# A change to a kernel

A Trainium2 kernel in Tile. Each change is traced through the code before it is run; then its result is given, and at the end why.

## The inputs

From the reference program:

~~~python
D_MODEL = 1024
BATCH = 1
SEQ = 512
DEPTH = 2
HEAD_DIM = 64
ROPE_THETA = 10000.0
NORM_EPS = 1e-6
D_FF = 4 * D_MODEL
Q_BLOCK = 128
A_HEADS = D_MODEL // (2 * HEAD_DIM)
IDX_HEADS = 4
DSA_TOPK = 256
B_HEADS = D_MODEL // (2 * HEAD_DIM)
B_KV_GROUPS = 2
CMP_BLOCK = 32
CMP_STRIDE = 16
CMP_HIDDEN = 256
SLC_BLOCK = 64
SLC_TOPN = 16
WINDOW = 512
C_HEADS = D_MODEL // (2 * HEAD_DIM)
EVEN_SPLITS = (A_HEADS * HEAD_DIM, HEAD_DIM, HEAD_DIM, IDX_HEADS * HEAD_DIM, HEAD_DIM, IDX_HEADS, B_HEADS * HEAD_DIM, 6 * B_KV_GROUPS * HEAD_DIM, 3 * B_HEADS)
EVEN_IN = sum(EVEN_SPLITS)
EVEN_MIX = (A_HEADS + B_HEADS) * HEAD_DIM
ODD_MIX = C_HEADS * 2 * HEAD_DIM
ODD_IN = 3 * ODD_MIX
kernel_name = 'hybrid_dsa_nsa_diffattn_trunk'
_drawn_inputs = setup_inputs
def setup_inputs(seed: int = 0) -> dict:
    key = jax.random.key(seed)
    ks = jax.random.split(key, 16)
    ne = (DEPTH + 1) // 2
    no = DEPTH // 2
    def nrm(k, shape, fan_in):
        return jax.random.normal(k, shape, jnp.float32) * (fan_in ** -0.5)
    def gain(k, shape):
        return 1.0 + 0.05 * jax.random.normal(k, shape, jnp.float32)
    return {
        'x': jax.random.normal(ks[0], (BATCH, SEQ, D_MODEL), jnp.float32),
        'mix_norm_g': gain(ks[1], (DEPTH, D_MODEL)),
        'mlp_norm_g': gain(ks[2], (DEPTH, D_MODEL)),
        'even_w_in': nrm(ks[3], (ne, D_MODEL, EVEN_IN), D_MODEL),
        'even_cmp_pe': 0.02 * jax.random.normal(ks[4], (ne, 2, CMP_BLOCK, HEAD_DIM), jnp.float32),
        'even_cmp_w1': nrm(ks[5], (ne, 2, CMP_BLOCK * HEAD_DIM, CMP_HIDDEN), CMP_BLOCK * HEAD_DIM),
        'even_cmp_w2': nrm(ks[6], (ne, 2, CMP_HIDDEN, HEAD_DIM), CMP_HIDDEN),
        'even_w_out': nrm(ks[7], (ne, EVEN_MIX, D_MODEL), EVEN_MIX),
        'odd_w_in': nrm(ks[8], (no, D_MODEL, ODD_IN), D_MODEL),
        'odd_lambda': 0.1 * jax.random.normal(ks[9], (no, 4, HEAD_DIM), jnp.float32),
        'odd_subln_g': gain(ks[10], (no, 2 * HEAD_DIM)),
        'odd_w_out': nrm(ks[11], (no, ODD_MIX, D_MODEL), ODD_MIX),
        'mlp_w_up': nrm(ks[12], (DEPTH, D_MODEL, D_FF), D_MODEL),
        'mlp_w_down': nrm(ks[13], (DEPTH, D_FF, D_MODEL), D_FF),
        'final_norm_g': gain(ks[14], (D_MODEL,)),
    }
def setup_inputs(seed=0):
    import zlib
    import numpy as np
    out = dict(_drawn_inputs(seed))
    spreads = {}
    factors = {'even_cmp_pe': 8.0, 'odd_lambda': 8.0}
    for name, (base, spread) in spreads.items():
        noise = np.random.default_rng([zlib.crc32(name.encode()), seed]).standard_normal(out[name].shape)
        drawn = base * np.exp(spread * noise) if base else spread * noise
        out[name] = jnp.asarray(drawn.astype(out[name].dtype))
    for name, factor in factors.items():
        out[name] = (out[name] * factor).astype(out[name].dtype)
    return out
~~~

## The kernel

This version passes the check below. Parts that the changes do not touch are left out, as marked.

~~~python
import math
from contextlib import ExitStack
import concourse.bass as bass
import concourse.tile as tile
from concourse import mybir
from concourse._compat import with_exitstack
from concourse.masks import make_identity
F32 = mybir.dt.float32
F32R = mybir.dt.float32r
BF = mybir.dt.bfloat16
AF = mybir.ActivationFunctionType
OP = mybir.AluOpType
AX = mybir.AxisListType
T, D, FF = 512, 1024, 4096
NT, ND = 4, 8
EPS = 1e-6
BIG = 1.0e30
LAMBDA_INIT = 0.8 - 0.6 * math.exp(-0.3)
# ... lines 19 to 74 stand in the diff
        split(wh, wl, raw, eng)
        return wh, wl
    def mm3(o, ah, al, bh, bl, start, stop):
        nc.tensor.matmul(o, ah, bh, start=start, stop=False)
        nc.tensor.matmul(o, ah, bl, start=False, stop=False)
        nc.tensor.matmul(o, al, bh, start=False, stop=stop)
    def rstd_of(src):
        ss = small.tile([128, NT, 2], F32, name="ss")
        for c in range(2):
            for t in range(NT):
                junk = small.tile([128, 512], BF, name="junk", bufs=1)
                nc.scalar.activation(junk, src[:, t, c * 512:(c + 1) * 512], AF.Square,
                                     accum_out=ss[:, t, c:c + 1])
        v = small.tile([128, NT], F32, name="v")
        nc.vector.tensor_tensor(v, ss[:, :, 0], ss[:, :, 1], op=OP.add)
        nc.vector.tensor_scalar(v, v, 1.0 / D, EPS, op0=OP.mult, op1=OP.add)
        ln = small.tile([128, NT], F32, name="ln")
        nc.scalar.activation(ln, v, AF.Ln)
        r0 = small.tile([128, NT], F32, name="r0")
# ... lines 94 to 97 left out
        nc.vector.tensor_scalar(q, q, -0.5, 1.5, op0=OP.mult, op1=OP.add)
        r = small.tile([128, NT], F32, name="r")
        nc.vector.tensor_tensor(r, r0, q, op=OP.mult)
        return r
    def xtiles():
        return [xpool.tile([128, 2, T], F32R, name="x4", tag="x4") for _ in range(8)]
    def xsl(xt, lo, c, sl=slice(None)):
        return xt[2 * (c // 2) + lo][:, c % 2, sl]
    def trans_in(g0):
        xt = xtiles()
        for c in range(ND):
            ps = bank()
            for t in range(NT):
                nc.tensor.transpose(ps[:, t * 128:(t + 1) * 128], h[:, t, c * 128:(c + 1) * 128], ident)
            g = gcol[:, g0 + c:g0 + c + 1]
            xh, xl = xsl(xt, 0, c), xsl(xt, 1, c)
            nc.scalar.activation(xh, ps, AF.Copy, scale=g)
# ... lines 115 to 121 stand in the diff
                kk = 2 * kb + k
                for t in range(NT):
                    s = slice(t * 128, (t + 1) * 128)
                    mm3(o[t][:, :n], xsl(xt, 0, k0 + kk, s), xsl(xt, 1, k0 + kk, s), wh[:, k], wl[:, k],
                        kk == 0, kk == nk - 1)
        return o
    def out_proj(xt, k0, nk, W, eng=None):
        for c in range(2):
            o = gemm_tok(xt, k0, nk, W, c * 512, 512, eng)
# ... lines 131 to 138 stand in the diff
        with tc.tile_pool(name=f"mlp{layer}", bufs=2) as mp:
            for half in range(2):
# ... lines 141 to 147 stand in the diff
                            kk = 2 * kb + k
                            for f in range(4):
                                s = slice(f * 128, (f + 1) * 128)
                                mm3(o[f], wh[:, k, s], wl[:, k, s], xsl(xt, 0, kk), xsl(xt, 1, kk),
                                    kk == 0, kk == ND - 1)
                    uh = mp.tile([128, 4, T], F32R, name="uh", bufs=4)
                    ul = mp.tile([128, 4, T], F32R, name="ul", bufs=4)
                    for f in range(4):
                        ru = mp.tile([128, T], F32, name="ru")
                        nc.scalar.activation(ru, o[f], AF.Relu)
                        v = mp.tile([128, T], F32, name="vu")
                        nc.vector.tensor_tensor(v, o[f], ru, op=OP.mult)
# ... lines 160 to 166 stand in the diff
                            kk = 2 * kb + k
                            uh, ul = us[kk // 4]
                            for t in range(NT):
                                s = slice(t * 128, (t + 1) * 128)
                                mm3(o[t], uh[:, kk % 4, s], ul[:, kk % 4, s], wh[:, k], wl[:, k],
                                    kk == 0, kk == 15)
                    for t in range(NT):
                        hs = h[:, t, c * 512:(c + 1) * 512]
                        nc.vector.scalar_tensor_tensor(hs, o[t], r2[:, t:t + 1], hs, op0=OP.mult, op1=OP.add)
    def tables(r):
        tq = small.tile([128, 2, NT, 2, 32], F32, name="tq", bufs=1)
        tk = small.tile([128, 2, NT, 2, 32], F32, name="tk", bufs=1)
        for t in range(NT):
            rt = r[:, t:t + 1]
            nc.vector.tensor_scalar(tk[:, 0, t], cs[:, 0, t, None, :].to_broadcast([128, 2, 32]), rt, None,
                                    op0=OP.mult)
            nc.vector.tensor_scalar(tk[:, 1, t, 0], cs[:, 1, t], rt, -1.0, op0=OP.mult, op1=OP.mult)
            nc.vector.tensor_scalar(tk[:, 1, t, 1], cs[:, 1, t], rt, None, op0=OP.mult)
        nc.vector.tensor_scalar(tq, tk, -0.125, None, op0=OP.mult)
        return tq, tk
# ... lines 187 to 194 stand in the diff
        for s in range(2):
            nc.vector.tensor_tensor(t2[:, :, s * 32:(s + 1) * 32], v[:, :, 1 - s],
# ... lines 197 to 229 stand in the diff
        tq, tk = tables(r)
# ... lines 231 to 291 stand in the diff
                nc.gpsimd.memset(xc[c][64:, :, T - 16:].bitcast(F32), 0.0)
            o = gemm_tok(xt, 0, ND, w_in0, 1476, 512, nc.gpsimd)
            for t in range(NT):
                ro = rope(tp, o[t], 8, tk, t)
                put_k(tp, ro[:, 4:6], ks, t)
                for g in range(2):
                    put_v(o[t][:, 384 + g * 64:448 + g * 64], t, vb[g], 0)
                for c in range(2):
                    xab = t2([128, 2, 2, 64], name="xab")
                    pc = pet[:, c][:, None].to_broadcast([128, 2, 2, 64])
                    if c == 0:
                        nc.vector.tensor_tensor(xab, ro[:, 0:2, None, :].to_broadcast([128, 2, 2, 64]), pc, op=OP.add)
                    else:
                        for a in range(2):
                            nc.vector.scalar_tensor_tensor(
                                xab[:, :, a], o[t][:, 128:256].rearrange("p (g d) -> p g d", g=2), r[:, t:t + 1],
                                pet[:, c, a][:, None, :].to_broadcast([128, 2, 64]), op0=OP.mult, op1=OP.add)
                    cst = t2([128, 2, 2, 128], F32R, name="cst")
                    split(cst[:, 0].rearrange("p g e -> p (g e)"), cst[:, 1].rearrange("p g e -> p (g e)"),
                          xab.rearrange("p g a d -> p (g a d)"))
                    ps = bank(F32R)
                    for i in range(4):
                        nc.tensor.transpose(ps[:, tsl(i)], cst[:, i // 2, i % 2], ident_r)
                    pv = ps.rearrange("p (i q) -> p i q", i=4).bitcast(F32)
                    nc.scalar.copy(xc[c][:64, :, tsl(t)], pv[:64])
                    if t == 0:
                        nc.scalar.copy(xc[c][64:, :, 0:112], pv[64:, :, 16:])
                    else:
                        nc.scalar.copy(xc[c][64:, :, t * 128 - 16:t * 128 + 112], pv[64:])
            o = gemm_tok(xt, 0, ND, w_in0, 1988, 280, nc.gpsimd)
            for t in range(NT):
                ro = rope(tp, o[t], 2, tk, t)
                put_k(tp, ro, kw, t)
                for g in range(2):
                    put_v(o[t][:, 128 + g * 64:192 + g * 64], t, vb[g], 1)
                sg = small.tile([128, 24], F32, name="sg")
                nc.vector.tensor_scalar(sg, o[t][:, 256:280], r[:, t:t + 1], None, op0=OP.mult)
                nc.scalar.activation(sg, sg, AF.Exp, scale=-1.0)
                nc.vector.tensor_scalar(sg, sg, 1.0, None, op0=OP.add)
                nc.vector.reciprocal(gate[:, t].rearrange("p g j b -> p (g j b)"), sg)
            qb = [q4(), q4()]
            o = gemm_tok(xt, 0, ND, w_in0, 964, 512, nc.gpsimd)
# ... lines 334 to 345 stand in the diff
                    wl = wpool.tile([128, 4, 256], F32R, name="wl", tag="wl")
                    split(wh, wl, raw, nc.gpsimd)
                    for k in range(4):
                        l = lb * 4 + k
                        xv = xc[c].rearrange("p (a g) t -> p a (g t)", a=2)
                        sl = slice(l, 2 * T, 16)
                        mm3(ps[:64, :256], xv[:, 0, sl], xv[:, 1, sl], wh[:, k], wl[:, k], l == 0, l == 15)
                y = ps[:64, :256]
                u = t2([128, 256], name="gu")
                nc.scalar.activation(u[:64], y, AF.Square)
                nc.vector.tensor_scalar(u[:64], u[:64], 0.044715, 1.0, op0=OP.mult, op1=OP.add)
                nc.vector.tensor_tensor(u[:64], u[:64], y, op=OP.mult)
                e = t2([128, 256], name="ge")
                nc.scalar.activation(e[:64], u[:64], AF.Exp, scale=-GELU_C)
# ... lines 360 to 375 stand in the diff
                else:
# ... lines 377 to 397 stand in the diff
                sm = small.tile([128, 4], F32, name="sm", bufs=6)
                P = []
                for b in range(4 // hb):
                    s = bank()
# ... lines 402 to 411 stand in the diff
                                             accum_out=sm[:, j:j + 1])
                        P.append(e[:, i])
                rs = small.tile([128, 4], F32, name="rs", bufs=6)
                nc.vector.tensor_scalar(rs, sm, 1e-30, None, op0=OP.max)
                nc.vector.reciprocal(rs, rs)
                if gt is not None:
                    nc.vector.tensor_tensor(rs, rs, gt, op=OP.mult)
# ... lines 419 to 441 stand in the diff
                e = t2([128, 4, 32], name="ec")
                nc.vector.tensor_tensor(e, sv, nm[:, :, None].to_broadcast([128, 4, 32]), op=OP.subtract)
                nc.scalar.activation(e, e, AF.Exp, scale=-1.0)
                rs = small.tile([128, 4], F32, name="rs", bufs=6)
                nc.vector.tensor_reduce(rs, e, axis=AX.X, op=OP.add)
                nc.vector.tensor_scalar(rs, rs, 1e-30, None, op0=OP.max)
                nc.vector.reciprocal(rs, rs)
                nc.vector.tensor_tensor(rs, rs, gate[:, qt, g, :, 0], op=OP.mult)
                nc.vector.tensor_tensor(e, e, rs[:, :, None].to_broadcast([128, 4, 32]), op=OP.mult)
                pst = t2([128, 4, 3, 32], F32R, name="pst")
# ... lines 452 to 471 stand in the diff
                n = (t + 1) * 128
                sc = score[t]
                for _ in range(16):
                    m8 = small.tile([128, 8], F32, name="m8")
                    nc.vector.max(m8, sc)
                    nc.vector.match_replace(sc, m8, sc, -3.4e38)
                bias[t] = ep.tile([128, n], BF, name=f"bias{t}")
                nc.vector.tensor_scalar(bias[t], sc, -3.2e38, BIG, op0=OP.is_gt, op1=OP.mult)
            qa = [q4(), q4()]
            o = gemm_tok(xt, 0, ND, w_in0, 0, 512, nc.gpsimd)
# ... lines 482 to 505 stand in the diff
            nc.gpsimd.dma_start(lamb, lam[None].to_broadcast([128, 4, 64]))
            lt = op.tile([128, 2, 64], F32, name="lt")
            nc.vector.tensor_tensor(lt, lamb[:, 0::2], lamb[:, 1::2], op=OP.mult)
            ls = op.tile([128, 2], F32, name="ls")
            nc.vector.tensor_reduce(ls, lt, axis=AX.X, op=OP.add)
            nc.scalar.activation(ls, ls, AF.Exp)
            nlam = op.tile([128, 1], F32, name="nlam")
            nc.vector.tensor_tensor(nlam, ls[:, 1:2], ls[:, 0:1], op=OP.subtract)
            nc.vector.tensor_scalar(nlam, nlam, -LAMBDA_INIT, None, op0=OP.add)
# ... lines 515 to 517 left out
            ones = op.tile([128, 128], F32, name="ones")
            nc.vector.memset(ones, 1.0)
# ... lines 520 to 537 stand in the diff
                    nc.scalar.activation(vh[:, t], o[t], AF.Copy, scale=r[:, t:t + 1])
                    nc.vector.scalar_tensor_tensor(vl[:, t], o[t], r[:, t:t + 1], vh[:, t].bitcast(F32), op0=OP.mult,
                                                   op1=OP.subtract)
                return q, k, vh, vl
            def head(j, q, k, vh, vl, oh, ol):
# ... lines 543 to 549 stand in the diff
                    for b in range(2 // hb):
                        s = bank()
# ... lines 552 to 562 stand in the diff
                                                 scale=-1.0, accum_out=sm[:, c:c + 1])
                            es.append(e[:, i])
                    rs = small.tile([128, 2], F32, name="rs", bufs=6)
                    nc.vector.tensor_scalar(rs, sm, 1e-30, None, op0=OP.max)
                    nc.vector.reciprocal(rs, rs)
                    nc.vector.tensor_tensor(rs[:, 1:2], rs[:, 1:2], nlam, op=OP.mult)
# ... lines 569 to 586 stand in the diff
                nc.tensor.matmul(pss, ones_r, sh, start=True, stop=False)
# ... lines 588 to 594 stand in the diff
            ot = xtiles()
            for j in range(4):
                head(j, *p, xsl(ot, 0, j), xsl(ot, 1, j))
            p = project(1)
            for j in range(4):
                head(j, *p, xsl(ot, 0, 4 + j), xsl(ot, 1, 4 + j))
            out_proj(ot, 0, 4, w_out1, nc.gpsimd)
            out_proj(ot, 4, 4, w_out1, nc.gpsimd)
    if upto >= 1 and upto != 50:
        even()
    if upto >= 2:
        mlp(0)
    if upto >= 3 and upto != 50:
# ... lines 608 to 614 stand in the diff
        nc.vector.scalar_tensor_tensor(h[:, t], h[:, t], r[:, t:t + 1], gb, op0=OP.mult, op1=OP.mult)
        nc.sync.dma_start(out[0, t * 128:(t + 1) * 128], h[:, t])
# ... lines 617 to 620 left out
_OUTS = [((1, 512, 1024), 'float32')]
def _shape_constants():
# ... lines 623 to 634 stand in the diff
    from concourse.bass_utils import run_bass_kernel_spmd as _run
    nc = _bacc.Bacc("TRN2", target_bir_lowering=False, num_devices=1)
    arrays, args = {}, []
    def put(name, a):
        a = _np.ascontiguousarray(a)
        arrays[f"in_{name}_dram"] = a
        args.append(nc.dram_tensor(f"in_{name}_dram", a.shape, mybir.dt.from_np(a.dtype), kind="ExternalInput").ap())
# ... lines 642 to 646 left out
    for i, (shape, dtype) in enumerate(_OUTS):
        dt = mybir.dt.from_np(_np.dtype(dtype))
        args.append(nc.dram_tensor(f"out_{i}_dram", shape, dt, kind="ExternalOutput").ap())
# ... lines 650 to 653 left out
~~~

## The check

Each version is built for the chip and then run in the instruction-level simulator with its race detector on. The run must end, and the outputs must be finite and agree with the reference within bounds. A version can fail by a data race, a semaphore race, a deadlock, NaN or inf, wrong values, a read of memory that it has not written, or a refusal by the build. The simulator fills memory that was never written with NaN and refuses most reads of bytes that still belong to an earlier tile. Tile gives a tile its slot at its first write; tiles of one tag take their slots in the order in which the code first writes them, while other ready work may be reordered; a deadlock over slots is found when the kernel is built.

## Change 1, to the kernel above

~~~diff
--- before.py
+++ after.py
@@ -19,56 +19,48 @@
 GELU_C = 2.0 * math.sqrt(2.0 / math.pi)
 @with_exitstack
 def trunk_kernel(ctx, tc, x, mix_g, mlp_g, w_in0, pe, cw1, cw2, w_out0, w_in1, lam, sub_g, w_out1,
-                 w_up, w_down, fin_g, cos_d, sin_d, causal_d, cmpmask_d, out, upto=99):
+                 w_up, w_down, fin_g, const_d, out, upto=99):
     nc = tc.nc
     consts = ctx.enter_context(tc.tile_pool(name="consts", bufs=1))
     small = ctx.enter_context(tc.tile_pool(name="small", bufs=4))
-    xpool = ctx.enter_context(tc.tile_pool(name="xpool", bufs=10))
+    xpool = ctx.enter_context(tc.tile_pool(name="xpool", bufs=12))
     wpool = ctx.enter_context(tc.tile_pool(name="wpool", bufs=2))
-    psum = ctx.enter_context(tc.tile_pool(name="psum", bufs=8, space=bass.MemoryType.PSUM))
-    nc.scalar.preload_act_table_set("natural_log_exp_and_others")
-    def bank(dt=F32):
-        return psum.tile([128, 512], dt, name="ps", tag="ps")
+    psum = ctx.enter_context(tc.tile_pool(name="psum", bufs=1, space=bass.MemoryType.PSUM))
+    def bank(dt=F32, tag="s"):
+        return psum.tile([128, 512], dt, name="ps" + tag, tag=tag, bufs={"g": 4, "s": 2, "pt": 1, "o": 1}[tag])
+    cst = consts.tile([128, 1024], F32, name="cst")
+    nc.scalar.dma_start(cst, const_d)
+    ident, causal_f = cst[:, 0:128], cst[:, 128:256]
+    cmpm_f = cst[:, 256:384]
+    cs = cst[:, 384:640].rearrange("p (a t j) -> p a t j", a=2, t=NT)
+    sel = cst[:32, 640:896].rearrange("p (a q) -> p a q", a=2)
+    gv = consts.tile([32, 128], F32, name="gv")
+    nc.scalar.dma_start(gv[0:16], mix_g.rearrange("l (c p) -> (l c) p", p=128))
+    nc.scalar.dma_start(gv[16:32], mlp_g.rearrange("l (c p) -> (l c) p", p=128))
     h = consts.tile([128, NT, D], F32, name="h")
     xr = x[0].rearrange("(t p) d -> p t d", p=128)
     for c in range(4):
         nc.sync.dma_start(h[:, :, c * 256:(c + 1) * 256], xr[:, :, c * 256:(c + 1) * 256])
-    gv = consts.tile([32, 128], F32, name="gv")
-    for i in range(2):
-        nc.gpsimd.dma_start(gv[16 * i:16 * i + 8], mix_g[i].rearrange("(c p) -> c p", p=128))
-        nc.gpsimd.dma_start(gv[16 * i + 8:16 * i + 16], mlp_g[i].rearrange("(c p) -> c p", p=128))
-    cs = consts.tile([128, 2, NT, 32], F32, name="cs")
-    nc.gpsimd.dma_start(cs[:, 0], cos_d.rearrange("(t p) j -> p t j", p=128))
-    nc.gpsimd.dma_start(cs[:, 1], sin_d.rearrange("(t p) j -> p t j", p=128))
-    ident = consts.tile([128, 128], F32, name="ident")
-    make_identity(nc, ident)
+    nc.scalar.preload_act_table_set("natural_log_exp_and_others")
     ident_r = consts.tile([128, 128], F32R, name="ident_r")
     nc.vector.tensor_copy(ident_r, ident)
     ident_b = consts.tile([128, 128], BF, name="ident_b")
     nc.vector.tensor_copy(ident_b, ident)
     eps = consts.tile([128, 1], F32, name="eps")
     nc.vector.memset(eps, EPS)
-    gps = bank()
+    causal_b = consts.tile([128, 128], BF, name="causal_b")
+    nc.vector.tensor_scalar(causal_b, causal_f, BIG, None, op0=OP.mult)
+    cmpm_b = consts.tile([128, NT, 32], BF, name="cmpm_b")
+    nc.vector.tensor_scalar(cmpm_b.rearrange("p t n -> p (t n)"), cmpm_f, BIG, None, op0=OP.mult)
+    gps = bank(tag="o")
     nc.tensor.transpose(gps[:, :32], gv, ident[:32, :32])
     gcol = consts.tile([128, 32], F32, name="gcol")
     nc.vector.tensor_copy(gcol, gps[:, :32])
-    causal_f = consts.tile([128, 128], F32, name="causal_f")
-    nc.gpsimd.dma_start(causal_f, causal_d)
-    causal_b = consts.tile([128, 128], BF, name="causal_b")
-    nc.vector.tensor_scalar(causal_b, causal_f, BIG, None, op0=OP.mult)
-    caus01 = consts.tile([128, 128], F32, name="caus01")
-    nc.vector.tensor_scalar(caus01, causal_f, -1.0, 1.0, op0=OP.mult, op1=OP.add)
-    causfill = consts.tile([128, 128], F32, name="causfill")
-    nc.vector.tensor_scalar(causfill, causal_f, -3.0e38, None, op0=OP.mult)
-    cmpm_f = consts.tile([128, NT, 32], F32, name="cmpm_f")
-    nc.gpsimd.dma_start(cmpm_f, cmpmask_d.rearrange("(t p) n -> p t n", p=128))
-    cmpm_b = consts.tile([128, NT, 32], BF, name="cmpm_b")
-    nc.vector.tensor_scalar(cmpm_b, cmpm_f, BIG, None, op0=OP.mult)
     def split(dst_h, dst_l, src, eng=None):
         nc.scalar.copy(dst_h, src)
         (eng or nc.vector).tensor_tensor(dst_l, src, dst_h.bitcast(F32), op=OP.subtract)
     def wblock(W, k0, c0, n, eng=None, kc=2):
-        raw = wpool.tile([128, kc, n], F32, name="wraw", tag="wraw", bufs=3)
+        raw = wpool.tile([128, kc, n], F32, name="wraw", tag="wraw", bufs=2)
         nc.sync.dma_start(raw, W[k0 * 128:(k0 + kc) * 128, c0:c0 + n].rearrange("(k p) n -> p k n", p=128))
         wh = wpool.tile([128, kc, n], F32R, name="wh", tag="wh")
         wl = wpool.tile([128, kc, n], F32R, name="wl", tag="wl")
@@ -115,7 +107,7 @@
             nc.vector.scalar_tensor_tensor(xl, ps, g, xh.bitcast(F32), op0=OP.mult, op1=OP.subtract)
         return xt
     def gemm_tok(xt, k0, nk, W, c0, n, eng=None):
-        o = [bank() for _ in range(NT)]
+        o = [bank(tag="g") for _ in range(NT)]
         for kb in range(nk // 2):
             wh, wl = wblock(W, k0 + 2 * kb, c0, n, eng)
             for k in range(2):
@@ -131,8 +123,12 @@
             for t in range(NT):
                 hs = h[:, t, c * 512:(c + 1) * 512]
                 nc.vector.tensor_tensor(hs, o[t], hs, op=OP.add)
+    alt = [0]
+    def banks4():
+        alt[0] ^= 1
+        return [bank(tag=g) for g in (("g", "g", "g", "g") if alt[0] else ("s", "s", "pt", "o"))]
     def mlp(layer):
-        xt = trans_in(16 * layer + 8)
+        xt = trans_in(16 + 8 * layer)
         r = rstd_of(h)
         r2 = small.tile([128, NT], F32, name="r2")
         nc.vector.tensor_tensor(r2, r, r, op=OP.mult)
@@ -141,7 +137,7 @@
                 us = []
                 for fg in range(4):
                     c0 = (half * 4 + fg) * 512
-                    o = [bank() for _ in range(4)]
+                    o = banks4()
                     for kb in range(ND // 2):
                         wh, wl = wblock(w_up[layer], 2 * kb, c0, 512)
                         for k in range(2):
@@ -160,7 +156,7 @@
                         split(uh[:, f], ul[:, f], v)
                     us.append((uh, ul))
                 for c in range(2):
-                    o = [bank() for _ in range(NT)]
+                    o = banks4()
                     for kb in range(8):
                         wh, wl = wblock(w_down[layer], half * 16 + 2 * kb, c * 512, 512)
                         for k in range(2):
@@ -187,8 +183,8 @@
     def rope(pool, ps, nh, tab, t):
         n = nh * 64
         v = ps[:, :n].rearrange("p (a s j) -> p a s j", s=2, j=32)
-        t1 = pool.tile([128, nh, 64], F32, name="t1", tag="t2")
-        t2 = pool.tile([128, nh, 64], F32, name="t2", tag="t2")
+        t1 = pool.tile([128, nh, 64], F32, name="t1", tag="r")
+        t2 = pool.tile([128, nh, 64], F32, name="t2", tag="r")
         nc.vector.tensor_tensor(t1, ps[:, :n].rearrange("p (a e) -> p a e", e=64),
                                 tab[:, 0, t].rearrange("p s j -> p (s j)")[:, None, :].to_broadcast([128, nh, 64]),
                                 op=OP.mult)
@@ -197,33 +193,44 @@
                                     tab[:, 1, t, s][:, None, :].to_broadcast([128, nh, 32]), op=OP.mult)
         nc.vector.tensor_tensor(t1, t1, t2, op=OP.add)
         return t1
-    def stage(pool, o, nh):
-        st = pool.tile([128, nh, 2, 64], F32R, name="st", tag="t2")
-        split(st[:, :, 0], st[:, :, 1], o)
-        return st
     def tsl(t):
         return slice(t * 128, (t + 1) * 128)
-    def put_q(pool, o, dst, t):
-        st = stage(pool, o, 4)
+    def reserve(tl):
+        return tl, nc.gpsimd.memset(tl[:, 0, 0:1].bitcast(F32), 0.0)
+    def after(res, ins):
+        tc.add_manual_dep(ins.ins, res.ins.name,
+                          mybir.DependencyInfo(mybir.DependencyClass.NoSync, mybir.DependencyReason.DATA),
+                          reason="the destination is free")
+    def put_q(pool, o, dst, t, kind, res=None):
+        st = pool.tile([128, 4, 2, 64], F32R, name="st", tag="r")
+        if kind == 2:
+            sv = st.rearrange("p (a b) s d -> p a (b s) d", b=2)
+            ov = o.rearrange("p (a b) d -> p a b d", b=2)
+            split(sv[:, :, 0:4:3], sv[:, :, 1:3], ov)
+        else:
+            split(st[:, :, kind], st[:, :, 1 - kind], o)
         ps = bank(F32R)
         for j in range(4):
-            nc.tensor.transpose(ps[:, tsl(j)], st[:, j].rearrange("p a d -> p (a d)"), ident_r)
+            i = nc.tensor.transpose(ps[:, tsl(j)], st[:, j].rearrange("p a d -> p (a d)"), ident_r)
+            if res is not None and j == 0:
+                after(res, i)
         nc.scalar.copy(dst[:, :, tsl(t)], ps.rearrange("p (j q) -> p j q", j=4).bitcast(F32))
-    def put_k(pool, o, dst, t):
-        st = pool.tile([128, 2, 2, 2, 64], F32R, name="st", tag="t2")
-        ob = o[:, :, None, :].to_broadcast([128, 2, 2, 64])
-        for a in range(2):
-            nc.scalar.copy(st[:, a, 0], ob[:, a])
-            nc.vector.tensor_tensor(st[:, a, 1], ob[:, a], st[:, a, 0].bitcast(F32), op=OP.subtract)
+    def put_k(pool, o, dst, t, res=None):
+        st = pool.tile([128, 3, 2, 64], F32R, name="st", tag="r")
+        nc.scalar.copy(st[:, 0:2], o[:, :, None, :].to_broadcast([128, 2, 2, 64]))
+        nc.vector.tensor_tensor(st[:, 2], o, st[:, 0:2, 0].bitcast(F32), op=OP.subtract)
         ps = bank(F32R)
-        for j in range(4):
-            nc.tensor.transpose(ps[:, tsl(j)], st[:, j // 2, j % 2].rearrange("p a d -> p (a d)"), ident_r)
-        nc.scalar.copy(dst[:, :, tsl(t)], ps.rearrange("p (j q) -> p j q", j=4).bitcast(F32))
-    def qk(o, q, kh, kl, mo=None, mask=None):
-        nc.tensor.matmul(o, q, kh, start=True, stop=False)
+        for j in range(3):
+            i = nc.tensor.transpose(ps[:, tsl(j)], st[:, j].rearrange("p a d -> p (a d)"), ident_r)
+            if res is not None and j == 0:
+                after(res, i)
+        nc.scalar.copy(dst[:, :, tsl(t)], ps[:, :384].rearrange("p (j q) -> p j q", j=3).bitcast(F32))
+    def qk(o, q, k, i, ks, mo=None, mask=None):
+        half = slice(64 * i, 64 * i + 64)
+        nc.tensor.matmul(o, q, k[:, i, ks], start=True, stop=False)
         if mo is not None:
             nc.tensor.matmul(mo, ident_b, mask, start=False, stop=False)
-        nc.tensor.matmul(o, q, kl, start=False, stop=True)
+        nc.tensor.matmul(o, q[half], k[half, 2, ks], start=False, stop=True)
     def even():
         xt = trans_in(0)
         r = rstd_of(h)
@@ -231,61 +238,63 @@
         with ExitStack() as es:
             ep = es.enter_context(tc.tile_pool(name="ep", bufs=1))
             q4p = es.enter_context(tc.tile_pool(name="q4p", bufs=4))
-            tp = es.enter_context(tc.tile_pool(name="tp", bufs=13))
-            def t2(shape, dt=F32, name="tt"):
-                return tp.tile(shape, dt, name=name, tag="t2")
+            tp = es.enter_context(tc.tile_pool(name="tp", bufs=4))
+            def t2(shape, dt=F32, name="tt", tag="t2"):
+                return tp.tile(shape, dt, name=name, tag=tag, bufs={"t2": 3, "e": 6, "p": 4}[tag])
             def q4(dt=F32R):
                 return q4p.tile([128, 4, T], dt, name="q4", tag="q4")
-            kai = ep.tile([128, 4, T], F32R, name="kai")
-            ks = ep.tile([128, 4, T], F32R, name="ks")
-            kw = ep.tile([128, 4, T], F32R, name="kw")
-            va = ep.tile([128, 17, 64], F32R, name="va")
-            vb = [ep.tile([128, 33, 64], F32R, name=f"vb{g}") for g in range(2)]
-            for vt in (va, vb[0], vb[1]):
-                nc.gpsimd.memset(vt[:, 0::2].bitcast(F32), 0.0)
+            kai = ep.tile([128, 3, T], F32R, name="kai")
+            ks = ep.tile([128, 3, T], F32R, name="ks")
+            kw = ep.tile([128, 3, T], F32R, name="kw")
+            va = ep.tile([128, 8, 64], F32R, name="va")
+            vb = [ep.tile([128, 16, 64], F32R, name=f"vb{g}") for g in range(2)]
             wi = ep.tile([128, NT, 4], F32, name="wi")
             gate = ep.tile([128, NT, 2, 4, 3], F32, name="gate")
+            pe_s = ep.tile([32, 2, 64], F32, name="pe_s")
+            nc.scalar.dma_start(pe_s, pe.rearrange("c l d -> l c d"))
             pet = ep.tile([128, 2, 2, 64], F32, name="pet")
+            pps = bank(tag="o")
             for c in range(2):
                 for a in range(2):
-                    for p in range(8):
-                        nc.gpsimd.dma_start(pet[p * 16:(p + 1) * 16, c, a], pe[c, a * 16:(a + 1) * 16])
-            w2 = ep.tile([128, 2, 2, 2, 64], F32, name="w2")
-            for c in range(2):
-                for a in range(2):
-                    nc.gpsimd.dma_start(w2[:, c, :, a], cw2[c].rearrange("(k p) d -> p k d", p=128))
+                    nc.tensor.matmul(pps[:, (2 * c + a) * 64:(2 * c + a + 1) * 64], sel[:, a], pe_s[:, c], start=True,
+                                     stop=True)
+            nc.vector.tensor_copy(pet.rearrange("p c a d -> p (c a d)"), pps[:, :256])
+            w2 = ep.tile([128, 4, 64], F32, name="w2")
+            nc.scalar.dma_start(w2, cw2.rearrange("c (k p) d -> p (c k) d", p=128))
             kcd = ep.tile([128, 2, 2, 32], F32R, name="kcd")
-            vcd = ep.tile([96, 2, 3, 64], F32R, name="vcd")
-            nc.gpsimd.memset(vcd.bitcast(F32), 0.0)
+            vcd = ep.tile([96, 2, 64], F32R, name="vcd")
             def put_v(ps, t, vt, v):
-                b = 1 + (v * NT + t) * 4
+                b = (v * NT + t) * 2
                 rt = r[:, t:t + 1]
                 nc.scalar.activation(vt[:, b], ps, AF.Copy, scale=rt)
-                nc.vector.scalar_tensor_tensor(vt[:, b + 2], ps, rt, vt[:, b].bitcast(F32), op0=OP.mult,
+                nc.vector.scalar_tensor_tensor(vt[:, b + 1], ps, rt, vt[:, b].bitcast(F32), op0=OP.mult,
                                                op1=OP.subtract)
             qi = q4()
-            o = gemm_tok(xt, 0, ND, w_in0, 512, 452, nc.gpsimd)
+            o = gemm_tok(xt, 0, ND, w_in0, 512, 452)
             for t in range(NT):
                 ro = rope(tp, o[t], 7, tk, t)
-                put_q(tp, ro[:, 2:6], qi, t)
+                put_q(tp, ro[:, 2:6], qi, t, 1)
                 put_k(tp, ro[:, 0:7:6], kai, t)
                 put_v(o[t][:, 64:128], t, va, 0)
                 nc.vector.tensor_scalar(wi[:, t], o[t][:, 448:452], r[:, t:t + 1], None, op0=OP.mult)
             score = {}
             for t in range(1, NT):
                 n = (t + 1) * 128
-                sc = t2([128, n], name="sc")
+                sc = ep.tile([128, n], F32, name=f"sc{t}")
                 for j in range(4):
                     ps = bank()
-                    qk(ps[:, :n], qi[:, j, tsl(t)], kai[:, 2, :n], kai[:, 3, :n])
+                    qk(ps[:, :n], qi[:, j, tsl(t)], kai, 1, slice(0, n))
                     rel = t2([128, n], name="rel")
                     nc.scalar.activation(rel, ps[:, :n], AF.Relu)
                     if j == 0:
                         nc.vector.tensor_scalar(sc, rel, wi[:, t, 0:1], None, op0=OP.mult)
                     else:
                         nc.vector.scalar_tensor_tensor(sc, rel, wi[:, t, j:j + 1], sc, op0=OP.mult, op1=OP.add)
-                nc.vector.tensor_tensor(sc[:, t * 128:], sc[:, t * 128:], caus01, op=OP.mult)
-                nc.vector.tensor_tensor(sc[:, t * 128:], sc[:, t * 128:], causfill, op=OP.add)
+                cz = small.tile([128, 128], F32, name="cz", bufs=1)
+                nc.vector.tensor_scalar(cz, causal_f, -1.0, 1.0, op0=OP.mult, op1=OP.add)
+                nc.vector.tensor_tensor(sc[:, t * 128:], sc[:, t * 128:], cz, op=OP.mult)
+                nc.vector.scalar_tensor_tensor(sc[:, t * 128:], causal_f, -3.0e38, sc[:, t * 128:], op0=OP.mult,
+                                               op1=OP.add)
                 score[t] = sc
             xc = [q4(), q4()]
             for c in range(2):
@@ -334,12 +343,12 @@
             for t in range(NT):
                 ro = rope(tp, o[t], 8, tq, t)
                 for g in range(2):
-                    put_q(tp, ro[:, 4 * g:4 * g + 4], qb[g], t)
+                    put_q(tp, ro[:, 4 * g:4 * g + 4], qb[g], t, g)
             for c in range(2):
                 ps = bank()
                 wv = cw1[c].rearrange("(a l d) f -> a d l f", a=2, d=64)
                 for lb in range(4):
-                    raw = wpool.tile([128, 4, 256], F32, name="wraw", tag="wraw", bufs=3)
+                    raw = wpool.tile([128, 4, 256], F32, name="wraw", tag="wraw", bufs=2)
                     for a in range(2):
                         nc.sync.dma_start(raw[64 * a:64 * a + 64], wv[a, :, 4 * lb:4 * lb + 4])
                     wh = wpool.tile([128, 4, 256], F32R, name="wh", tag="wh")
@@ -360,16 +369,17 @@
                 nc.vector.tensor_scalar(e[:64], e[:64], 1.0, None, op0=OP.add)
                 nc.vector.reciprocal(e[:64], e[:64])
                 nc.vector.tensor_tensor(e[:64], e[:64], y, op=OP.mult)
-                ps2 = bank()
+                ps2 = bank(tag="o")
                 for k in range(2):
                     nc.tensor.transpose(ps2[:, k * 64:k * 64 + 64], e[:64, tsl(k)], ident[:64, :64])
                 yT = t2([128, 2, 64], name="yT")
                 nc.scalar.copy(yT.rearrange("p k n -> p (k n)"), ps2[:, :128])
-                ps3 = bank()
+                ps3 = bank(tag="o")
                 if c == 0:
-                    for k in range(2):
-                        nc.tensor.matmul(ps3[:, :64], w2[:, c, k].rearrange("p a d -> p (a d)"), yT[:, k],
-                                         start=k == 0, stop=k == 1)
+                    for a in range(2):
+                        for k in range(2):
+                            nc.tensor.matmul(ps3[64 * a:64 * a + 64, :64], w2[:, 2 * c + k], yT[:, k],
+                                             start=k == 0, stop=k == 1)
                     pk = ps3[:, :64].rearrange("p (g n) -> p g n", g=2)
                     nc.scalar.copy(kcd[:, 0], pk)
                     nc.vector.tensor_tensor(kcd[:, 1], pk, kcd[:, 0].bitcast(F32), op=OP.subtract)
@@ -377,21 +387,22 @@
                     for g in range(2):
                         pg = ps3[:32, 64 * g:64 * g + 64]
                         for k in range(2):
-                            nc.tensor.matmul(pg, yT[:, k, 32 * g:32 * g + 32], w2[:, c, k, 0], start=k == 0,
+                            nc.tensor.matmul(pg, yT[:, k, 32 * g:32 * g + 32], w2[:, 2 * c + k], start=k == 0,
                                              stop=k == 1)
                     for g in range(2):
                         pg = ps3[:32, 64 * g:64 * g + 64]
-                        nc.scalar.copy(vcd[:32, g, 1], pg)
-                        nc.scalar.copy(vcd[64:, g, 1], pg)
-                        nc.vector.tensor_tensor(vcd[32:64, g, 1], pg, vcd[:32, g, 1].bitcast(F32), op=OP.subtract)
+                        nc.scalar.copy(vcd[:32, g], pg)
+                        nc.scalar.copy(vcd[64:, g], pg)
+                        nc.vector.tensor_tensor(vcd[32:64, g], pg, vcd[:32, g].bitcast(F32), op=OP.subtract)
             ot = xtiles()
-            SLOT = (0, 2, 1, 3)
             def finish(po, c0, qt):
-                v = po[:, :256].rearrange("p (c q) -> p c q", c=2)
-                oh = ot[c0][:, :, tsl(qt)]
-                nc.scalar.copy(oh, v)
-                nc.vector.tensor_tensor(ot[c0 + 1][:, :, tsl(qt)], v, oh.bitcast(F32), op=OP.subtract)
-            def attend(po, first, last, qs, k, kcol, vt, v, qt, bias, gt):
+                v = po[:64].rearrange("p (c b q) -> p c b q", c=2, b=2)
+                for b in range(2):
+                    half = slice(64 * b, 64 * b + 64)
+                    oh = ot[c0][half, :, tsl(qt)]
+                    nc.scalar.copy(oh, v[:, :, b])
+                    nc.vector.tensor_tensor(ot[c0 + 1][half, :, tsl(qt)], v[:, :, b], oh.bitcast(F32), op=OP.subtract)
+            def attend(po, first, last, qs, k, ki, vt, v, qt, bias, gt):
                 n = (qt + 1) * 128
                 hb = (4, 2, 1, 1)[qt]
                 nm = small.tile([128, 4], F32, name="nm", bufs=6)
@@ -402,10 +413,10 @@
                     for i in range(hb):
                         si = s[:, i * n:(i + 1) * n]
                         mo, mask = (si[:, qt * 128:], causal_b) if bias is None else (si, bias)
-                        qk(si, qs[:, b * hb + i, tsl(qt)], k[:, kcol, :n], k[:, kcol + 1, :n], mo, mask)
+                        qk(si, qs[:, b * hb + i, tsl(qt)], k, ki, slice(0, n), mo, mask)
                     nc.vector.tensor_reduce(nm[:, b * hb:(b + 1) * hb], s[:, :hb * n].rearrange("p (i n) -> p i n", i=hb),
                                             axis=AX.X, op=OP.min)
-                    e = t2([128, hb, n], name="e")
+                    e = t2([128, hb, n], name="e", tag="e")
                     for i in range(hb):
                         j = b * hb + i
                         nc.scalar.activation(e[:, i], s[:, i * n:(i + 1) * n], AF.Exp, bias=nm[:, j:j + 1], scale=-1.0,
@@ -419,23 +430,20 @@
                 for j in range(4):
                     nc.vector.tensor_scalar(P[j], P[j], rs[:, j:j + 1], None, op0=OP.mult)
                 for kb in range(qt + 1):
-                    ps = bank()
+                    ps = bank(tag="pt")
                     for i in range(4):
-                        nc.tensor.transpose(ps[:, tsl(i)], P[SLOT[i]][:, tsl(kb)], ident)
-                    ph, pl = t2([128, 512], F32R, name="ph"), t2([128, 512], F32R, name="pl")
+                        nc.tensor.transpose(ps[:, tsl(i)], P[i][:, tsl(kb)], ident)
+                    ph, pl = t2([128, 512], F32R, name="ph", tag="p"), t2([128, 512], F32R, name="pl", tag="p")
                     split(ph, pl, ps)
-                    b = 1 + (v * NT + kb) * 4
-                    for par in range(2):
-                        vh, vl = [vt[:, z - par:z - par + 2].rearrange("p a d -> p (a d)") for z in (b, b + 2)]
-                        c = slice(par * 256, par * 256 + 256)
-                        st = first and kb == 0 and par == 0
-                        en = last and kb == qt and par == 1
-                        mm3(po[:, :256], vh, vl, ph[:, c], pl[:, c], st, en)
+                    b = (v * NT + kb) * 2
+                    mm3(po[:64], vt[:, b], vt[:, b + 1], ph, pl, first and kb == 0, last and kb == qt)
             def compressed(po, g, qt):
                 s = bank()
                 sv = s[:, :128].rearrange("p (j n) -> p j n", j=4)
                 for j in range(4):
-                    qk(sv[:, j], qb[g][:, j, tsl(qt)], kcd[:, 0, g], kcd[:, 1, g], sv[:, j], cmpm_b[:, qt])
+                    nc.tensor.matmul(sv[:, j], qb[g][:, j, tsl(qt)], kcd[:, 0, g], start=True, stop=False)
+                    nc.tensor.matmul(sv[:, j], ident_b, cmpm_b[:, qt], start=False, stop=False)
+                    nc.tensor.matmul(sv[:, j], qb[g][:, j, tsl(qt)], kcd[:, 1, g], start=False, stop=True)
                 nm = small.tile([128, 4], F32, name="nm", bufs=6)
                 nc.vector.tensor_reduce(nm, sv, axis=AX.X, op=OP.min)
                 nc.vector.tensor_scalar(nm, nm, 0.1 * BIG, None, op0=OP.min)
@@ -452,20 +460,18 @@
                 for a in range(2):
                     nc.scalar.copy(pst[:, :, a], e)
                 nc.vector.tensor_tensor(pst[:, :, 2], e, pst[:, :, 0].bitcast(F32), op=OP.subtract)
-                ps = bank(F32R)
+                ps = bank(F32R, "pt")
                 for i in range(4):
-                    nc.tensor.transpose(ps[:96, tsl(i)], pst[:, SLOT[i]].rearrange("p a n -> p (a n)"), ident_r)
+                    nc.tensor.transpose(ps[:96, tsl(i)], pst[:, i].rearrange("p a n -> p (a n)"), ident_r)
                 pc = t2([128, 512], F32R, name="pc")
                 nc.scalar.copy(pc[:96], ps[:96].bitcast(F32))
-                for par in range(2):
-                    nc.tensor.matmul(po[:, :256], vcd[:, g, 1 - par:3 - par].rearrange("p a d -> p (a d)"),
-                                     pc[:96, par * 256:par * 256 + 256], start=par == 0, stop=False)
+                nc.tensor.matmul(po[:64], vcd[:, g], pc[:96], start=True, stop=False)
             for g in range(2):
                 for qt in range(NT):
-                    po = bank()
+                    po = bank(tag="o")
                     compressed(po, g, qt)
-                    attend(po, False, False, qb[g], ks, 2 * g, vb[g], 0, qt, None, gate[:, qt, g, :, 1])
-                    attend(po, False, True, qb[g], kw, 2 * g, vb[g], 1, qt, None, gate[:, qt, g, :, 2])
+                    attend(po, False, False, qb[g], ks, g, vb[g], 0, qt, None, gate[:, qt, g, :, 1])
+                    attend(po, False, True, qb[g], kw, g, vb[g], 1, qt, None, gate[:, qt, g, :, 2])
                     finish(po, 4 + 2 * g, qt)
             bias = {}
             for t in range(1, NT):
@@ -482,24 +488,24 @@
             for t in range(NT):
                 ro = rope(tp, o[t], 8, tq, t)
                 for g in range(2):
-                    put_q(tp, ro[:, 4 * g:4 * g + 4], qa[g], t)
+                    put_q(tp, ro[:, 4 * g:4 * g + 4], qa[g], t, 0)
             for qt in range(NT):
                 for g in range(2):
-                    po = bank()
+                    po = bank(tag="o")
                     attend(po, True, True, qa[g], kai, 0, va, 0, qt, bias.get(qt), None)
                     finish(po, 2 * g, qt)
             out_proj(ot, 4, 4, w_out0, nc.gpsimd)
             out_proj(ot, 0, 4, w_out0, nc.gpsimd)
     def odd():
-        xt = trans_in(16)
+        xt = trans_in(8)
         r = rstd_of(h)
         tq, tk = tables(r)
         with ExitStack() as es:
             op = es.enter_context(tc.tile_pool(name="op", bufs=1))
-            q4p = es.enter_context(tc.tile_pool(name="q4o", bufs=10))
-            tp = es.enter_context(tc.tile_pool(name="to", bufs=14))
-            def t2(shape, dt=F32, name="tt"):
-                return tp.tile(shape, dt, name=name, tag="t2")
+            q4p = es.enter_context(tc.tile_pool(name="q4o", bufs=5))
+            tp = es.enter_context(tc.tile_pool(name="to", bufs=4))
+            def t2(shape, dt=F32, name="tt", tag="t2"):
+                return tp.tile(shape, dt, name=name, tag=tag, bufs={"t2": 4, "e": 7, "p": 4}[tag])
             def q4():
                 return q4p.tile([128, 4, T], F32R, name="q4", tag="q4")
             lamb = op.tile([128, 4, 64], F32, name="lamb")
@@ -520,18 +526,18 @@
             ones_r = op.tile([128, 128], F32R, name="ones_r")
             nc.vector.tensor_copy(ones_r, ones)
             def project(hf):
-                q = [q4(), q4()]
+                q, qres = zip(*[reserve(q4()) for _ in range(2)])
                 o = gemm_tok(xt, 0, ND, w_in1, hf * 512, 512, nc.gpsimd)
                 for t in range(NT):
                     ro = rope(tp, o[t], 8, tq, t)
                     for g in range(2):
-                        put_q(tp, ro[:, 4 * g:4 * g + 4], q[g], t)
-                k = [q4() for _ in range(4)]
+                        put_q(tp, ro[:, 4 * g:4 * g + 4], q[g], t, 2, qres[g])
+                k, kres = zip(*[reserve(q4p.tile([128, 3, T], F32R, name="k3", tag="k3", bufs=4)) for _ in range(4)])
                 o = gemm_tok(xt, 0, ND, w_in1, 1024 + hf * 512, 512, nc.gpsimd)
                 for t in range(NT):
                     ro = rope(tp, o[t], 8, tk, t)
                     for g in range(4):
-                        put_k(tp, ro[:, 2 * g:2 * g + 2], k[g], t)
+                        put_k(tp, ro[:, 2 * g:2 * g + 2], k[g], t, kres[g])
                 vh, vl = q4(), q4()
                 o = gemm_tok(xt, 0, ND, w_in1, 2048 + hf * 512, 512, nc.gpsimd)
                 for t in range(NT):
@@ -543,7 +549,7 @@
                 A = []
                 for qt in range(NT):
                     n = (qt + 1) * 128
-                    hb = 2 if qt < 2 else 1
+                    hb = 1
                     nm = small.tile([128, 2], F32, name="nm", bufs=6)
                     sm = small.tile([128, 2], F32, name="sm", bufs=6)
                     es = []
@@ -552,11 +558,11 @@
                         for i in range(hb):
                             c = b * hb + i
                             si = s[:, i * n:(i + 1) * n]
-                            qk(si, q[j // 2][:, 2 * (j % 2) + c, tsl(qt)], k[j][:, 2 * c, :n], k[j][:, 2 * c + 1, :n],
-                               si[:, qt * 128:], causal_b)
+                            qk(si, q[j // 2][:, 2 * (j % 2) + c, tsl(qt)], k[j], c, slice(0, n), si[:, qt * 128:],
+                               causal_b)
                         nc.vector.tensor_reduce(nm[:, b * hb:(b + 1) * hb],
                                                 s[:, :hb * n].rearrange("p (i n) -> p i n", i=hb), axis=AX.X, op=OP.min)
-                        e = t2([128, hb, n], name="e")
+                        e = t2([128, hb, n], name="e", tag="e")
                         for i in range(hb):
                             c = b * hb + i
                             nc.scalar.activation(e[:, i], s[:, i * n:(i + 1) * n], AF.Exp, bias=nm[:, c:c + 1],
@@ -569,18 +575,20 @@
                     nc.vector.tensor_scalar(es[0], es[0], rs[:, 0:1], None, op0=OP.mult)
                     nc.vector.scalar_tensor_tensor(es[0], es[1], rs[:, 1:2], es[0], op0=OP.mult, op1=OP.add)
                     A.append(es[0])
-                po = bank()
+                po = bank(tag="o")
                 for kb in range(NT):
                     n = (NT - kb) * 128
-                    ps = bank()
+                    ps = bank(tag="pt")
                     for qt in range(kb, NT):
                         nc.tensor.transpose(ps[:, tsl(qt - kb)], A[qt][:, tsl(kb)], ident)
-                    ph, pl = t2([128, n], F32R, name="ph"), t2([128, n], F32R, name="pl")
+                    ph, pl = t2([128, n], F32R, name="ph", tag="p"), t2([128, n], F32R, name="pl", tag="p")
                     split(ph, pl, ps[:, :n])
                     v = slice(j * 128, j * 128 + 128)
                     mm3(po[:, kb * 128:], vh[:, kb, v], vl[:, kb, v], ph, pl, kb == 0, kb == NT - 1)
+                oc = t2([128, T], name="oc")
+                nc.scalar.copy(oc, po)
                 sq = t2([128, T], name="sq")
-                nc.scalar.activation(sq, po, AF.Square)
+                nc.scalar.activation(sq, oc, AF.Square)
                 sh, sl = t2([128, T], F32R, name="sh"), t2([128, T], F32R, name="sl")
                 split(sh, sl, sq, nc.gpsimd)
                 pss = bank()
@@ -588,7 +596,7 @@
                 nc.tensor.matmul(pss, ones_r, sl, start=False, stop=True)
                 nc.scalar.activation(sq, pss, AF.Ln, scale=1.0 / 128, bias=eps)
                 nc.scalar.activation(sq, sq, AF.Exp, scale=-0.5)
-                nc.vector.tensor_tensor(sq, po, sq, op=OP.mult)
+                nc.vector.tensor_tensor(sq, oc, sq, op=OP.mult)
                 nc.scalar.activation(oh, sq, AF.Copy, scale=subg)
                 nc.vector.scalar_tensor_tensor(ol, sq, subg, oh.bitcast(F32), op0=OP.mult, op1=OP.subtract)
             p = project(0)
@@ -608,7 +616,7 @@
         odd()
     if upto >= 4:
         mlp(1)
-    gb = wpool.tile([128, D], F32, name="gb", tag="wraw", bufs=3)
+    gb = wpool.tile([128, D], F32, name="gb", tag="wraw", bufs=2)
     nc.sync.dma_start(gb, fin_g[None, :].to_broadcast([128, D]))
     r = rstd_of(h)
     for t in range(NT):
@@ -623,12 +631,17 @@
     import numpy as np
     inv = np.float32(1.0) / np.power(10000.0, np.arange(0, 64, 2) / 64.0).astype(np.float32)
     ang = (np.arange(512, dtype=np.float32)[:, None] * inv[None, :]).astype(np.float64)
+    cos, sin = np.cos(ang).astype(np.float32), np.sin(ang).astype(np.float32)
     k = np.arange(128)
-    causal = (k[None, :] > k[:, None]).astype(np.float32)
-    n = np.arange(32)
-    cmpm = ((16 * n + 31)[None, :] > np.arange(512)[:, None]).astype(np.float32)
-    return {'cos': np.cos(ang).astype(np.float32), 'sin': np.sin(ang).astype(np.float32),
-            'causal': causal, 'cmpmask': cmpm}
+    c = np.zeros((128, 1024), np.float32)
+    c[:, 0:128] = np.eye(128)
+    c[:, 128:256] = k[None, :] > k[:, None]
+    t = np.arange(512).reshape(4, 128).T
+    c[:, 256:384] = ((16 * np.arange(32) + 31)[None, None, :] > t[:, :, None]).reshape(128, 128)
+    c[:, 384:640] = np.stack([a.reshape(4, 128, 32).transpose(1, 0, 2) for a in (cos, sin)], 1).reshape(128, 256)
+    for a in range(2):
+        c[:32, 640 + 128 * a:768 + 128 * a] = np.arange(32)[:, None] == a * 16 + k[None, :] % 16
+    return {'consts': c}
 def kernel(**inputs):
     import numpy as _np
     import concourse.bacc as _bacc
~~~

### Trace

1. Hunks in order.
- Constants: one `cst` DMA holds `ident`, masks, `cs`, `sel`; `gv` reordered; xpool 10→12; PSUM tags g4, s2, pt1, o1; `wraw` bufs 3→2.
- `gemm_tok` uses tag g; `banks4` alternates gggg and s,s,pt,o; gain offsets `16 + 8 * layer` and `trans_in(8)`.
- `rope`, `put_q`, `put_k` use tag r (4 slots); `put_q` gains `kind`; k tiles have 3 planes; `qk` uses a 64-row second matmul; `reserve`, `after`.
- Even pools shrink (t2 3, e 6, p 4); `va`, `vb`, `vcd` lose zero padding; `pet` by matmul; `w2` reshaped; `sc` in `ep`.
- `ps2`, `ps3`, `po` on tag o; `finish`, `attend`, `compressed` use `po[:64]`.
- Odd: q4o 10→5, k3 ×4, `hb = 1`, `oc` copy, e 7.
- Host constants packed.

2. Constants. `ident` 0:128, causal 128:256, cmpm 256:384, `cs` 384:640, `sel` 640:896 match the host writes. `gv` rows: mix layer 0 at 0–7, mix layer 1 at 8–15, mlp at 16–31, so offsets 0, 8, 16, 24 are right. `sel[l, a, q]` is 1 for l = 16a + q%16, so `pet[q,c,a] = pe[c,16a+q%16]`, the old layout; four single-matmul groups write disjoint columns 0:256. The argument-list lines (642–646) are left out.

3. `qk` layout. `put_k`: planes 0 and 1 hold hi of head 0 or 1 twice; plane 2 is [lo0|lo1], from `st[:, 0:2, 0]`. For i=0 the query needs hi in rows 0:64, for i=1 in rows 64:128. `kind` 0 writes [hi|lo], `kind` 1 writes [lo|hi]. `qi` kind 1 with index 1, `qa` kind 0 with index 0, `qb[g]` kind g with index g all agree. Kind 2: indices 0 and 3 get hi, 1 and 2 get lo, so even heads are [hi|lo], odd heads [lo|hi], matching c. `q[half]` and `k[half, 2, ks]` both start at partition 64i, 0 or 64, as the Trainium skill, "TensorE: Matmul & The Clock Gate", requires for a row tile. `compressed` uses duplicated `kcd`, indifferent to order.

4. Same bank, different rows? In `qk` the 128-row matmul and the 64-row matmul write one bank with no semaphore. In `attend` with hb 4 or 2, every 64-row matmul into a bank uses the same half (`ki` fixed), separated by full-array matmuls. In `head`, c=0 and c=1 use different row tiles; `hb = 1` gives `range(2 // hb)` two separate `s = bank()` tiles, which removes that pairing. A full-array matmul beside a half-array one is not two row tiles of one tiling mode; a modest risk of a reported bank conflict stays.

5. PSUM flags. `ps3[64 * a:...]`: a=0 covers quadrants 0–1, a=1 quadrants 2–3, each group closed at k=1; the Trainium skill, "PSUM — Partial Sum Buffer", makes quadrants independent. `po[:64]` starts once in `compressed`, 512 columns, then accumulates; `s` and `pt` are other banks. `finish`: columns are head 2c+b, written to partitions 64b of chunk c. The subtract reads one PSUM and one SBUF input, so the two-SBUF-input quadrant rule does not apply. `vcd` rows 0:32, 32:64, 64:96 are all written for both g, so the dropped memset is unneeded. `put_v`: b max 6 (+1 = 7 < 8) and 14 (+1 = 15 < 16).

6. PSUM slots, tag o (1): `gps`, `pps`, `ps2`, `ps3`, `po` follow one another; `ps2` is released by the `yT` copy, which `ps3` needs anyway. `e[:64] * y` holds an s bank only. `banks4`: ten calls per half, the fourth bank of each set waits on readers of the set two earlier, which are earlier in program order. During `gemm_tok` readers, g holds 4 and `put_q` takes s: no cycle.

7. Tag r, 4 slots. First group: `t1`, `t2`, then two `st`; `t2` frees after the add. In the 1476 group `ro` lives into the c loop, up to the add of c = 0, and the loop's `xab` and `cst` use tag t2 (two live of 3). Could t+1 take the slots t needs? Same-tag first writes follow code order: t1, t2, st…, then the next t1. In odd k, four `st` rotate beside `ro`; each frees after its transposes.

8. Cycle through s banks? In `project(1)`, `put_q` copies into a q4 slot that frees only after `head` calls, which need s. Tag-s first writes follow code order, so head banks come first; `reserve` also takes the slot by memset. `after(res, i)` passes the transpose as source and the memset as target, or the reverse. If the memset waits on the transpose: the transpose writes PSUM and does not depend on the destination, the copy follows the memset by write-after-write. For g, memsets wait on each t's first transpose: memset after transpose t=3, copy t=0 after the memset (both write `[:, 0, 0:1]`), and `ps` of t=0 holds an s slot until that copy. That would be a cycle with 2 slots. The call `add_manual_dep(ins.ins, res.ins.name, ...)` names the edge on the transpose with the memset's name as its dependency, in the same form as an edge from an instruction to the one it queues behind; under that reading the transpose waits for the memset and no cycle forms. The direction is not fixed by the printed lines.

9. q4o count, 5 slots: q ×2, vh, vl = 4 live; `project(1)` takes one spare, then waits for heads. k3: 4 live of 4. Even q4p: `qi`, `xc`×2, then `qb`×2 needs `qi` freed after scores: 4 live; `qa` follows `xc` release. Tag e: `head` keeps 4 `A` plus 1 = 5 of 7; `attend` 4 of 6. Odd t2: `oc`, `sq`, `sh`, `sl` = 4 of 4, the next `oc` waits on earlier readers. `compressed`: `e`, `pst`, `pc` = 3 of 3. GELU: `u`, `e`, `yT` = 3.

10. SBUF per partition, KiB. Common: consts 16+4+0.5+0.5+0.25+0.25+0.25+0.13 ≈ 22; xpool 48; wpool 24; small about 7.5; total about 101.5. Odd: q4 40, k3 24, r 8, t2 8, e 14, p 8, op about 3 = 105; total about 206.5. Old odd: q4 80, tp 28, op 3 = 111, with xpool 40, wpool 28: 179, consts about 20.5. New: 105+48+24 = 177, consts about 22, `cz` 0.5: about equal. In bytes, the changed parts: old 81920+28672+40960+28672 = 180224 plus dropped constants 3584 = 183808; new 40960+24576+38912+49152+24576 = 178176 plus 4096+512 = 182784, 1024 less than a fit that passed. Even: q4p 32, k 18, v 10, sc 4.5, bias 2.3, misc 4, tp 8+6+12+8 = 34: about 105 against old 32+24+21+26+6 = 109 with the +4 common and about +1 consts: about 1–2 KiB above old even, yet near the odd total. MLP adds 4 to a smaller load (72).

11. xpool 12: `ot` tiles 4–7 are first written while 8 `xt` live: 12. Tiles 0–3 come after the `qa` gemm frees `xt`. Odd: `ot` 0–3 beside `xt` = 12; 4–7 after `project(1)`.

12. Weighing. No fault is certain. The riskiest new access is the 64-row matmul in `qk`, closed for opposite halves by `hb = 1`; the `after` direction and the tight SBUF sum remain possible build failures. The forecast is a pass.

Verdict before the run: it passes the check (chance of passing: 57 in 100).

### Result

The version passed the check.

## Why change 1 passed

A near version failed with a data race:

~~~text
PsumBankConflict: PSUM bank conflict (core 0): PE WRITE(pss_7132) and the earlier PE WRITE(pss_7132) both use PSUM bank 2, partitions 0-31, and nothing orders them: the earlier instruction is PE instruction #3933 and engine PE is only synchronized with PE instructions through #3878. PSUM collision: two Tensor Engine matmuls from different row tiles (stationary operands at SBUF partitions 0 and 64, tiling mode 64x128) write the same PSUM bank quadrant (partitions 0-127 and 0-127) without ordering. The PE array runs different row tiles of one tiling mode concurrently; on trn2 this is NRT error 1004 (PSUM_COLLISION) at 4 or more fp32 columns per matmul and silently wrong sums at 1-2 columns.
[cut]
~~~

From that version to this one:

~~~diff
--- before.py
+++ after.py
@@ -550,5 +550,5 @@
                 for qt in range(NT):
                     n = (qt + 1) * 128
-                    hb = 2 if qt < 2 else 1
+                    hb = 1
                     nm = small.tile([128, 2], F32, name="nm", bufs=6)
                     sm = small.tile([128, 2], F32, name="sm", bufs=6)
~~~

The tightest place was the new last line of `qk`, `nc.tensor.matmul(o, q[half], k[half, 2, ks], start=False, stop=True)`, with `half = slice(64 * i, 64 * i + 64)`. It is a 64-row matmul at partition 0 or 64. In `head` the index is `c`, so the two maps use opposite row tiles.

With `hb = 2 if qt < 2 else 1`, `range(2 // hb)` runs once for qt 0 and 1. One `s = bank()` then takes c=0 and c=1: columns 0:128 and 128:256, or 0:256 and 256:512. That is the message's pair, since the one line that differs removes it: "partitions 0 and 64, tiling mode 64x128", in `pss_7132`, the name that `"ps" + tag` gives for tag s.

The deciding rule stands in the message and in the Trainium skill, "PSUM — Partial Sum Buffer": different row tiles of one tiling mode must not write one bank quadrant unordered, whatever the columns. The two agree. `hb = 1` gives each c its own tile.

The same `qk` stands in the passing kernel. In `attend`, `ki` is fixed per call, so a shared bank sees one half only. The kernel before the change used full 128-row operands, which made `hb = 2` safe there. The pass was in the simulator; the chip is not run.

The trace in hindsight. Step 4 decided it: `hb = 1` separates the row tiles.

False:
- Step 6, "ten calls per half": four up plus two down make six.
- Step 10, old "consts about 20.5": the printed old constants sum to about 21.4 KiB.
- Step 10, old even "= 109": it leaves out the `bias` tiles, 2.25 KiB, which the new sum counts. With them the new even total is slightly below the old one, not 1–2 KiB above it.
- Step 1, "Even pools shrink (t2 3, e 6, p 4)": the `ep` tiles shrink, but `tp` grows from 13 slots to 17 with tag r's 4.

Settled by the result: the `after` edge builds without a cycle, SBUF fits, and a full-array matmul beside a half-array one raises no simulator conflict. Step 8 rested on a guess about edge direction. Step 10's small-pool and `op` sizes rested on estimates, and step 2 on left-out lines.

To carry over. When a change cuts a matmul's operands to a 64-partition slice chosen by an index, list every index value that writes one PSUM tile. Opposite halves in one tiling mode that write one bank quadrant need separate tiles, or a wait or an explicit drain between them, even when their columns are disjoint.
